# A change to a kernel

A Trainium2 kernel in Tile for eight cores. Each change is traced through the code before it is run; then its result is given, and at the end why.

## The inputs

From the reference program:

~~~python
D_MODEL = 2048
BATCH = 1
SEQ = 256
DEPTH = 1
CTX_LEN = 256
GRID_W = 64
MIX_WIDTH = D_MODEL
HYENA_WIDTH = MIX_WIDTH // 2
HYENA_GROUPS = 8
HYENA_PROJ = 3 * HYENA_WIDTH
FILTER_BANDS = 16
FILTER_EMB = 1 + 2 * FILTER_BANDS
FILTER_HIDDEN = 64
FILTER_TARGET = 1e-2
FILTER_FAST_PCT = 0.3
FILTER_SLOW_PCT = 1.5
GLA_HEADS = 8
GLA_DV = (MIX_WIDTH - HYENA_WIDTH) // GLA_HEADS
GLA_DK = GLA_DV // 2
GLA_QK = GLA_HEADS * GLA_DK
GLA_V = GLA_HEADS * GLA_DV
GLA_RANK = 16
GLA_GATE_TAU = 16.0
GLA_CHUNK = 64
GLA_STATE_COLS = GLA_QK + GLA_V + 2 * GLA_RANK
GLA_PROJ = GLA_STATE_COLS + GLA_QK + GLA_V
IN_WIDTH = HYENA_PROJ + GLA_PROJ
D_FF = 5632
NORM_EPS = 1e-6
kernel_name = 'hybrid_hyena_gla_dit_block'
~~~

The reference program's inputs, by name, type and shape, before any split over the cores:

~~~text
x: bfloat16 [1, 256, 2048]
c: bfloat16 [1, 2048]
ctx: bfloat16 [1, 256, 2048]
c_ctx: bfloat16 [2048]
w_mod: bfloat16 [1, 2048, 12288]
b_mod: bfloat16 [1, 12288]
g_attn: bfloat16 [1, 2048]
w_in: bfloat16 [1, 2048, 6176]
hy_conv: bfloat16 [1, 3, 3072]
hy_w1: bfloat16 [1, 33, 64]
hy_b1: bfloat16 [1, 64]
hy_freq: bfloat16 [1, 64]
hy_w2: bfloat16 [1, 64, 64]
hy_b2: bfloat16 [1, 64]
hy_w3: bfloat16 [1, 64, 2048]
hy_bias: bfloat16 [1, 1024]
hy_out_g: bfloat16 [1, 1024]
gla_wg_f: bfloat16 [1, 16, 512]
gla_bg_f: bfloat16 [1, 512]
gla_wg_b: bfloat16 [1, 16, 512]
gla_bg_b: bfloat16 [1, 512]
gla_out_g: bfloat16 [1, 128]
w_out: bfloat16 [1, 2048, 2048]
g_ffn: bfloat16 [1, 2048]
ffn_w_up: bfloat16 [1, 2048, 11264]
ffn_conv: bfloat16 [1, 3, 3, 5632]
ffn_w_down: bfloat16 [1, 5632, 2048]
g_final: bfloat16 [2048]
~~~

## The kernel

This version passes the check below. Parts that the changes do not touch are left out, as marked.

~~~python
import numpy as np
import ml_dtypes
import concourse.bass as bass
from concourse import mybir
from concourse.replica_groups import get_hbm_peer
BF = mybir.dt.bfloat16
F32 = mybir.dt.float32
U8 = mybir.dt.uint8
ACT = mybir.ActivationFunctionType
ALU = mybir.AluOpType
CORES = ("core_a", "core_b", "hbm")
SLICES = ("hbm", "core_a", "core_b")
GROUPS = [list(range(8))]
EPS = 1e-6
SIGMA = [4 * (r % 2) + r // 2 for r in range(8)]
PE_CONV = (4, 5)
def input_shard_spec():
    last = lambda n, ax: (None,) * (n - 1) + (ax,)
    return {
        "x": last(3, "hbm"),
        "ctx": last(3, "hbm"),
        "w_in": (None, "hbm", None),
        "g_attn": last(2, SLICES),
        "g_ffn": last(2, SLICES),
        "g_final": last(1, SLICES),
        "w_out": last(3, SLICES),
        "hy_bias": last(2, CORES),
        "hy_out_g": last(2, CORES),
        "gla_wg_f": last(3, CORES),
        "gla_bg_f": last(2, CORES),
        "gla_wg_b": last(3, CORES),
        "gla_bg_b": last(2, CORES),
        "ffn_conv": last(4, CORES),
        "ffn_w_down": (None, CORES, None),
    }
def _constants():
    bf = ml_dtypes.bfloat16
    n = np.arange(128)
    ident = np.eye(128)
    ones = np.full((128, 128), 1.0 / 128)
    small = np.concatenate([ident, ones], axis=1).astype(bf)
    j = np.arange(256)[:, None]
    f = np.arange(256)[None, :]
    ang = 2 * np.pi * j * (f + 0.5) / 512
    def tiles(a):
        return a.reshape(2, 128, 256).transpose(1, 0, 2).reshape(128, 512)
    dft = np.concatenate([tiles(np.cos(ang)), tiles(np.sin(ang)), tiles(np.cos(ang).T), tiles(np.sin(ang).T)], axis=1).astype(bf)
    mask = (n[:, None] <= n[None, :]).astype(np.uint8)
    mask = np.concatenate([mask, mask], axis=1)
    pos = np.arange(256, dtype=np.float64)
    t = pos / 255
    bands = np.arange(1, 17)
    a2 = (2 * np.pi / 256) * pos[:, None] * bands[None, :]
    z = np.concatenate([t[:, None], np.cos(a2), np.sin(a2)], axis=1).astype(np.float32)
    deltas = np.abs(np.linspace(np.log(1e-2) / 1.5, np.log(1e-2) / 0.3, 1024))
    decay = np.exp(-t[:, None] * deltas[None, :])
    fwd = decay.reshape(2, 128, 8, 128)
    bwd = decay.copy()
# ... lines 59 to 69 left out
def kernel(tc, ins, outs):
# ... lines 71 to 76 left out
    c_zt = nc.inline_tensor(zt_np, name="c_zt")
    c_pcore = nc.inline_tensor(pcore_np, name="c_pcore")
    c_f32 = nc.inline_tensor(f32_np, name="c_f32")
    V, S, G, P, SP = nc.vector, nc.scalar, nc.gpsimd, nc.tensor, nc.sync
    pid_s, pid_g, pid_v, pid_a = SP.partition_id(), G.partition_id(), V.partition_id(), S.partition_id()
# ... lines 82 to 86 left out
    with tc.sbuf_pool(name="sb", bufs=1) as sb, tc.psum_pool(name="ps", bufs=4) as pp, tc.manual_schedule():
        BUFS = {"s16": 3, "s8": 7, "s4": 6, "t2": 6, "t1": 10, "tu": 6}
        def st(shape, dt=BF, name=None, tag=None):
            if tag is None:
                return sb.tile(shape, dt, name=name)
            return sb.tile(shape, dt, name=name, tag=tag, bufs=BUFS[tag])
        def bank(dt=F32, name="bank"):
            return pp.tile([128, 512 if dt == F32 else 1024], dt, name=name, tag="bank", bufs=4)
        def big(name):
            return pp.tile([128, 2, 512], F32, name=name, tag="big", bufs=2)
        def after(later, first):
            tc.add_manual_dep(later.ins, first.ins.name, mybir.DependencyInfo(mybir.DependencyClass.Sync, mybir.DependencyReason.DATA))
        queue = []
        def load(dst, src, depth=4, gate=None):
            d = SP.dma_start(out=dst, in_=src)
            if gate is not None:
                after(d, gate)
            if len(queue) >= depth:
                after(d, queue[-depth])
            queue.append(d)
            return d
        def flat(ap, p="p a b -> p (a b)"):
            return ap.rearrange(p)
        S.preload_act_table_set("silu_and_others")
        crow = st([32, 128], name="crow")
        S.dma_start(out=crow[0:16, :], in_=ins["c"].rearrange("a (k p) -> (a k) p", p=128))
        S.dma_start(out=crow[16:32, :], in_=ins["c_ctx"].rearrange("(k p) -> k p", p=128))
        csm = st([128, 256], name="csm")
        S.dma_start(out=csm[:], in_=c_small[:, :])
        ident, ones = csm[:, 0:128], csm[:, 128:256]
        xr = ins["x"].rearrange("a (t p) d -> p (a t) d", p=128)
        cr = ins["ctx"].rearrange("a (t p) d -> p (a t) d", p=128)
        cin = st([128, 2, 1024], name="cin", tag="s4")
        xin = st([128, 2, 1024], name="xin", tag="s4")
        for dst, src in ((cin, cr), (xin, xr)):
            for t in range(2):
                load(dst[:, t, :], src[:, t, :], 8)
        wm1 = st([128, 16, 2, 256], name="wm1", tag="s16")
        wmod = ins["w_mod"].rearrange("a (k p) (s n) -> p (a k) s n", p=128, s=6)
        def load_mod(dst, sec, k0, k1, depth=4, gate=None):
            return load(dst, wmod[:, k0:k1, sec, bass.ds(slice_s, 256)], depth, gate)
        for s in (0, 1):
            load_mod(wm1[:, 0:8, s, :], s, 0, 8)
        zt = st([33, 256], F32, name="zt", tag="t1")
        G.dma_start(out=zt[:], in_=c_zt[:, :])
        w1b = st([33, 64], name="w1b")
        G.dma_start(out=w1b[:], in_=ins["hy_w1"].rearrange("a k n -> (a k) n"))
        fvec = st([64, 3], name="fvec")
        with nc.allow_non_contiguous_dma("64 element vectors"):
            for i, nm in enumerate(("hy_b1", "hy_freq", "hy_b2")):
                G.dma_start(out=fvec[:, i:i + 1], in_=ins[nm].rearrange("a n -> n a"))
        w2b = st([64, 64], name="w2b")
        G.dma_start(out=w2b[:], in_=ins["hy_w2"].rearrange("a k n -> (a k) n"))
        cf = st([128, 129], F32, name="cf")
        G.dma_start(out=cf[:], in_=c_f32[:, :])
        identf, epst = cf[:, 0:128], cf[:, 128:129]
        bmod = st([1, 6, 256], name="bmod")
        G.dma_start(out=bmod[:], in_=ins["b_mod"].rearrange("a (s n) -> a s n", s=6)[:, :, bass.ds(slice_g, 256)])
        rowa = st([4, 128], name="rowa")
        G.dma_start(out=rowa[0:2, :], in_=ins["g_attn"].rearrange("a (j p) -> (a j) p", p=128))
        G.dma_start(out=rowa[2:4, :], in_=ins["g_ffn"].rearrange("a (j p) -> (a j) p", p=128))
        w3b = st([64, 2, 128], name="w3b")
        w3r = ins["hy_w3"].rearrange("a k (s n) -> (a k) s n", s=2)
        G.dma_start(out=w3b[:], in_=w3r[:, :, bass.ds(pid_g * 128, 128)])
        onesr = st([1, 128], name="onesr")
        V.memset(onesr[:], 1.0)
        onesf = st([8, 128], F32, name="onesf")
        V.memset(onesf[:], 1.0 / 2048)
        wg = st([32, 128], name="wg")
        V.memset(wg[:], 0.0)
        zb = st([128, 64], name="zb")
        V.memset(zb[:], 0.0)
        zer = st([128, 512], F32, name="zer", tag="t2")
# ... lines 160 to 164 left out
        sqv = st([128, 1024], name="sqv", tag="t2")
        def square(col, src, eng):
            if eng is S:
                return S.activation(sqj[:], src, ACT.Square, accum_out=ssq[:, col:col + 1])
            return V.scalar_tensor_tensor(sqv[:], src, 1.0, src, ALU.mult, ALU.mult, accum_out=ssq[:, col:col + 1])
        pc = bank(BF)
        P.transpose(pc[:, 0:32], crow[:], ident[0:32, 0:32])
        sc = st([128, 32], name="sc")
        square(0, cin[:, 0, :], S)
        square(1, cin[:, 1, :], V)
        S.activation(sc[:], pc[:, 0:32], ACT.Silu)
        square(2, xin[:, 0, :], S)
        last_sq = square(3, xin[:, 1, :], V)
        w1f = st([33, 64], F32, name="w1f")
        V.tensor_copy(w1f[:], w1b[:])
        fv = st([64, 3], F32, name="fv")
        V.tensor_copy(fv[:], fvec[:])
        frq = st([64, 1], F32, name="frq")
        V.tensor_scalar(frq[:], fv[:, 1:2], float(1.0 / (2 * np.pi)), None, ALU.mult)
        w2f = st([64, 64], F32, name="w2f")
        V.tensor_copy(w2f[:], w2b[:])
        MAGIC = 12582912.0
        def sine(dst, src, bias):
            u = st([64, 256], F32, name="su", tag="t1")
            r = st([64, 256], F32, name="sr", tag="t1")
            V.tensor_scalar(u[:], src, bias, frq[:], ALU.add, ALU.mult)
            V.tensor_scalar(r[:], u[:], MAGIC, None, ALU.add)
            V.tensor_scalar(r[:], r[:], MAGIC, None, ALU.subtract)
            V.tensor_tensor(u[:], u[:], r[:], ALU.subtract)
            S.activation(dst, u[:], ACT.Sin, scale=6.283185)
        f1 = st([64, 256], F32, name="f1", tag="t1")
        f2 = st([64, 256], F32, name="f2", tag="t1")
        pf1 = bank()
        P.matmul(pf1[0:64, 0:256], lhsT=w1f[:], rhs=zt[:], start=True, stop=True)
        sine(f1[:], pf1[0:64, 0:256], fv[:, 0:1])
        pf2 = bank()
        P.matmul(pf2[0:64, 0:256], lhsT=w2f[:], rhs=f1[:], start=True, stop=True)
        sine(f2[:], pf2[0:64, 0:256], fv[:, 2:3])
        S.preload_act_table_set("natural_log_exp_and_others")
        modall = st([128, 8, 8], F32, name="modall")
        ssall = st([128, 8, 4], F32, name="ssall")
        mine = st([128, 2, 4], F32, name="mine")
        xT = {k: st([128, 8, 256], name="xT" + k, tag="s4") for k in ("c", "x")}
        with tc.collective(replica_groups=GROUPS, shared_outs=[modall[:], ssall[:]], sems=2) as cc:
            inc0 = cc.remote_dma_broadcast_einops(ssall[:], ssq[:], remote_sem=cc.sems[0], repeat="R p f -> S p R f")
            cc.wait_inc(cc.sems[0], inc0, acquire=[ssall[:]])
            for s in (0, 1):
                load_mod(wm1[:, 8:16, s, :], s, 8, 16, gate=last_sq)
            w3f = st([64, 256], F32, name="w3f", tag="t1")
            V.tensor_copy(w3f[:], flat(w3b[:]))
            prA = bank(BF)
            P.transpose(prA[:, 0:4], rowa[:], ident[0:4, 0:4])
            prm = st([128, 4], F32, name="prm")
            V.tensor_copy(prm[:], prA[:, 0:4])
            pm = bank(name="pm")
            def gemv(k0, k1):
                for k in range(k0, k1):
                    for b in range(4):
                        P.matmul(pm[:, 2 * b:2 * b + 2], lhsT=wm1[:, k, b // 2, (b % 2) * 128:(b % 2 + 1) * 128], rhs=sc[:, k:k + 17:16], start=(k == 0 and b == 0), stop=False, skip_group_check=True)
            gemv(0, 8)
            sst = st([128, 4], F32, name="sst")
            V.tensor_tensor(sst[:], ssall[:, 0, :], ssall[:, 1, :], ALU.add)
            rst = st([128, 4], F32, name="rst")
            S.activation(rst[:], sst[:], ACT.Ln, scale=1.0 / 2048, bias=epst)
            S.activation(rst[:], rst[:], ACT.Exp, scale=-0.5)
            def normalise(key, src, t, col, eng):
                V.tensor_scalar(src[:, t, :], src[:, t, :], rst[:, col:col + 1], None, ALU.mult)
                pb = bank(BF)
                for k in range(8):
                    P.transpose(pb[:, k * 128:(k + 1) * 128], src[:, t, k * 128:(k + 1) * 128], ident)
                dst = xT[key][:, :, t * 128:(t + 1) * 128]
                if eng is S:
                    S.activation(dst, pb[:].rearrange("p (k n) -> p k n", k=8), ACT.Copy)
                else:
                    V.tensor_copy(dst, pb[:].rearrange("p (k n) -> p k n", k=8))
            normalise("c", cin, 0, 0, S)
            normalise("c", cin, 1, 1, V)
            gemv(8, 16)
            for b in range(4):
                P.matmul(pm[:, 2 * b:2 * b + 2], lhsT=bmod[:, b // 2, (b % 2) * 128:(b % 2 + 1) * 128], rhs=onesr[:, 0:2], start=False, stop=(b == 3), skip_group_check=True)
            V.tensor_copy(mine[:, :, 2:4], pm[:, 0:4].rearrange("p (j c) -> p j c", j=2))
            for j in range(2):
                last_mine = V.tensor_scalar(mine[:, j, 0:2], pm[:, 4 + 2 * j:6 + 2 * j], 1.0, prm[:, j:j + 1], ALU.add, ALU.mult)
            inc1 = cc.remote_dma_broadcast_einops(modall[:], flat(mine[:]), remote_sem=cc.sems[1], repeat="R p f -> S p R f")
            cc.wait_inc(cc.sems[1], inc1, acquire=[modall[:]])
            normalise("x", xin, 0, 2, S)
            normalise("x", xin, 1, 3, V)
        win = ins["w_in"].rearrange("a (k p) n -> p (a k) n", p=128)
        wA = st([128, 8, 416], name="wA", tag="s16")
        wQ = st([128, 8, 384], name="wQ")
        wH = st([128, 3, 8, 256], name="wH", tag="s16")
        def load_in(dst, col, step, width, gate=None, split=1):
            n = 8 // split
            for k in range(0, 8, n):
                src = win[:, k:k + n, bass.ds(q_s * step + col, width)] if step else win[:, k:k + n, col:col + width]
                load(dst[:, k:k + n, :], src, gate=gate)
        load_in(wA[:, :, 0:128], 3072, 128, 128)
        load_in(wA[:, :, 128:384], 3584, 256, 256, gate=last_mine, split=2)
# ... lines 263 to 271 left out
        xsl = st([128, 2, 256], name="xsl")
        load(xsl[:], xr[:, :, bass.ds(q_s * 256, 256)])
        wO = st([128, 16, 256], name="wO", tag="s8")
        wor = ins["w_out"].rearrange("a (k p) n -> p (a k) n", p=128)
        for k in (8, 12, 0, 4):
            load(wO[:, k:k + 4, :], wor[:, k:k + 4, :])
        wm2 = {}
        for s in (2, 4, 3):
            wm2[s] = st([128, 16, 256], name="wm2_%d" % s, tag="s8")
            for k in range(0, 16, 4):
                load_mod(wm2[s][:, k:k + 4, :], s, k, k + 4)
        pcore = st([128, 768], name="pcore")
        G.dma_start(out=pcore[:], in_=c_pcore[bass.ds(pid_g, 1), :, :].rearrange("a p n -> p (a n)"))
        dec = pcore[:, 0:512].rearrange("p (t n) -> p t n", t=2)
        qsel, ksel = pcore[:, 512:640], pcore[:, 640:768]
        G.dma_start(out=wg[0:16, 0:64], in_=ins["gla_wg_f"].rearrange("a k n -> (a k) n"))
        G.dma_start(out=wg[16:32, 64:128], in_=ins["gla_wg_b"].rearrange("a k n -> (a k) n"))
        rowb = st([12, 128], name="rowb")
        G.dma_start(out=rowb[0:9, :], in_=ins["hy_conv"].rearrange("a k (s n) -> (a k s) n", s=3)[:, bass.ds(pid_g * 128, 128)])
        G.dma_start(out=rowb[9:10, :], in_=ins["hy_out_g"][:, :])
        G.dma_start(out=rowb[10:11, :], in_=ins["gla_out_g"][:, :])
        G.dma_start(out=rowb[11:12, 0:64], in_=ins["gla_bg_f"][:, :])
        G.dma_start(out=rowb[11:12, 64:128], in_=ins["gla_bg_b"][:, :])
        msel = st([128, 4, 8], F32, name="msel")
        V.tensor_copy(msel[:], modall[:].rearrange("p (q e) f -> p q e f", e=2)[:, :, bass.ds(my_v, 1), :].rearrange("p q e f -> p q (e f)"))
        for key, o in (("c", 1), ("x", 0)):
            for k in range(8):
                q, j = k // 2, k % 2
                V.tensor_scalar(xT[key][:, k, :], xT[key][:, k, :], msel[:, q, 4 * j + o:4 * j + o + 1], msel[:, q, 4 * j + 2 + o:4 * j + 3 + o], ALU.mult, ALU.add)
        cx, xx = xT["c"], xT["x"]
        payA = st([128, 2, 224], name="payA")
        payB = st([128, 2, 160], name="payB")
        payQ = st([128, 512], name="payQ")
        payG = st([128, 256], name="payG")
        payH = st([128, 3, 256], name="payH")
        recA = st([128, 2, 224], name="recA")
        recB = st([128, 2, 160], name="recB")
        recQ = st([128, 512], name="recQ")
        recG = st([128, 256], name="recG")
        recH = [st([128, 256], name="recH%d" % s) for s in range(3)]
# ... lines 312 to 314 left out
        with tc.collective(replica_groups=GROUPS, shared_outs=[a[:] for a in mixer_outs], sems=9) as cc:
            def swap(dst, src, sem):
                for arm in tc.SwitchCoreId([mybir.EngineType.Pool]):
                    pr = get_hbm_peer(arm.pa)
                    cc.remote_dma(dst, src, remote_sem=cc.sems[sem], pid=pr.peer_pid, routing_id=pr.peer_routing_id, dma_engine_mask=pr.peer_dma_mask)
                cc.wait_inc(cc.sems[sem], 16, acquire=[dst])
            def gather(dst, src, sem):
                inc = cc.remote_dma_broadcast_einops(dst, src, remote_sem=cc.sems[sem], repeat="R p f -> S p R f")
                cc.wait_inc(cc.sems[sem], inc, acquire=[dst])
            mem = lambda ap, i: ap.rearrange("p t (m n) -> p t m n", m=2)[:, :, bass.ds(i, 1), :].rearrange("p t m n -> p t (m n)")
            pc_ = big("pctx")
            for k in range(8):
                for t in range(2):
                    P.matmul(pc_[:, t, 0:416], lhsT=cx[:, k, t * 128:(t + 1) * 128], rhs=wA[:, k, :], start=(k == 0), stop=(k == 7))
            S.activation(payA[:, :, 0:64], mem(pc_[:, :, 0:128], peer_a), ACT.Copy)
            S.activation(payA[:, :, 64:192], mem(pc_[:, :, 128:384], peer_a), ACT.Copy)
            S.activation(payA[:, :, 192:224], pc_[:, :, 384:416], ACT.Copy)
            swap(recA[:], payA[:], 0)
            px_ = big("pxvr")
            for k in range(8):
                for t in range(2):
                    P.matmul(px_[:, t, 0:288], lhsT=xx[:, k, t * 128:(t + 1) * 128], rhs=wA[:, k, 128:416], start=(k == 0), stop=(k == 7))
            S.activation(payB[:, :, 0:128], mem(px_[:, :, 0:256], peer_a), ACT.Copy)
            S.activation(payB[:, :, 128:160], px_[:, :, 256:288], ACT.Copy)
            swap(recB[:], payB[:], 1)
            ckv = st([128, 2, 192], name="ckv")
            xv = st([128, 2, 128], name="xv")
            rs = st([128, 4, 32], name="rs")
            V.tensor_tensor(rs[:, 2:4, :], pc_[:, :, 384:416], recA[:, :, 192:224], ALU.add)
            V.tensor_tensor(ckv[:, :, 0:64], mem(pc_[:, :, 0:128], my_v), recA[:, :, 0:64], ALU.add)
            V.tensor_tensor(ckv[:, :, 64:192], mem(pc_[:, :, 128:384], my_v), recA[:, :, 64:192], ALU.add)
            V.tensor_tensor(rs[:, 0:2, :], px_[:, :, 256:288], recB[:, :, 128:160], ALU.add)
            V.tensor_tensor(xv[:], mem(px_[:, :, 0:256], my_v), recB[:, :, 0:128], ALU.add)
# ... lines 348 to 352 left out
            swap(recQ[:], payQ[:], 2)
            def pair_features(w):
                ph = bank()
                for m in range(2):
                    for k in range(8):
                        P.matmul(ph[:, m * 256:(m + 1) * 256], lhsT=w[:, k, m * 128:(m + 1) * 128], rhs=xx[:, k, :], start=(k == 0), stop=(k == 7))
                return ph
            def part(ph, i):
                return ph[:].rearrange("p (m n) -> p m n", m=2)[:, bass.ds(i, 1), :].rearrange("p m n -> p (m n)")
            p_g = pair_features(wQ[:, :, 128:384])
# ... lines 363 to 383 left out
            cvs = {}
            def hyena_in(s):
                ph = pair_features(wH[:, s, :, :])
                S.activation(payH[:, s, :], part(ph, peer_a), ACT.Copy)
                swap(recH[s][:], payH[:, s, :], 4 + s)
                return ph
            def hyena_conv(s, ph):
                u = st([128, 256], F32, name="u%d" % s, tag="tu")
                V.tensor_tensor(u[:], part(ph, my_v), recH[s][:], ALU.add)
                t = st([128, 256], F32, name="cv%d" % s, tag="tu")
                S.activation(t[:], u[:], ACT.Copy, scale=tap(s, 1))
                V.scalar_tensor_tensor(t[:, 1:256], u[:, 0:255], tap(s, 0), t[:, 1:256], ALU.mult, ALU.add)
                V.scalar_tensor_tensor(t[:, 0:255], u[:, 1:256], tap(s, 2), t[:, 0:255], ALU.mult, ALU.add)
                cvs[s] = t
# ... lines 398 to 402 left out
            A = st([128, 512], F32, name="A", tag="t2")
# ... lines 404 to 460 left out
            for c in range(2):
                lo, hi = slice(c * 128, c * 128 + 64), slice(c * 128 + 64, (c + 1) * 128)
                al = slice(c * 128, (c + 1) * 128)
                F, B = slice(0, 64), slice(64, 128)
# ... lines 465 to 527 left out
            V.tensor_tensor(gs[:], gs[:], eg[:], ALU.mult)
            def group_rstd(src, nm):
                sq = st([128, 256], name="sq" + nm, tag="t1")
                S.activation(sq[:], src, ACT.Square)
                pn = bank()
                P.matmul(pn[:, 0:256], lhsT=ones, rhs=sq[:], start=True, stop=True)
                r = st([128, 256], F32, name="r" + nm, tag="t1")
                S.activation(r[:], pn[:, 0:256], ACT.Ln, bias=epst)
                S.activation(r[:], r[:], ACT.Exp, scale=-0.5)
                return r
# ... lines 538 to 573 left out
        for h in range(2):
# ... lines 575 to 596 left out
            xsT = st([128, 2, 256], name="xsT")
            S.activation(xsT[:], pxt[:, 0:512].rearrange("p (j n) -> p j n", j=2), ACT.Copy)
            pcw = bank(BF)
            for i in range(6):
                m = 128 if i < 5 else 64
                P.transpose(pcw[0:m, i * 10:i * 10 + 9], crw[:, i * 128:i * 128 + m], ident[0:9, 0:9])
            cw = st([128, 6, 9], F32, name="cw")
# ... lines 604 to 606 left out
            for half, w0 in ((1, 8), (0, 0)):
                for j in range(2):
                    for R in range(8):
                        P.matmul(pO[j][:, 0:256], lhsT=wO[:, w0 + R, j * 128:(j + 1) * 128], rhs=yall[half][:, R, :], start=(half == 1 and R == 0), stop=(half == 0 and R == 7))
        x1T = st([128, 2, 256], F32, name="x1T", tag="t2")
        sq1 = st([128, 2, 256], name="sq1", tag="t1")
        hall = [st([128, 8, 258], name="hall%d" % j, tag="s4") for j in range(2)]
        ssa = st([8, 256], F32, name="ssa", tag="t1")
        ssm = st([1, 256], F32, name="ssm", tag="t1")
        V.tensor_copy(hm[:, :, 256], mod2[:, 2, :])
        with tc.collective(replica_groups=GROUPS, shared_outs=[hall[0][:], hall[1][:], ssa[:]], sems=3) as cc:
            incs = []
            pss = bank()
            for j in range(2):
                V.scalar_tensor_tensor(x1T[:, j, :], pO[j][:, 0:256], mod2[:, 0, j:j + 1], xsT[:, j, :], ALU.mult, ALU.add)
                V.tensor_scalar(hm[:, j, 0:256], x1T[:, j, :], mod2[:, 1, j:j + 1], None, ALU.mult)
                incs.append(cc.remote_dma_broadcast_einops(hall[j][:], hm[:, j, :], remote_sem=cc.sems[j], repeat="R p f -> S p R f"))
# ... lines 624 to 626 left out
            incs.append(cc.remote_dma_broadcast_einops(ssa[:], ssm[:], remote_sem=cc.sems[2], repeat="R p f -> S (R p) f"))
            for i, dst in enumerate((hall[0], hall[1], ssa)):
                cc.wait_inc(cc.sems[i], incs[i], acquire=[dst[:]])
        wdn = ins["ffn_w_down"].rearrange("a r n -> (a r) n")
        wD = [st([128, 2, 2048], name="wD%d" % i, tag="s8") for i in range(3)]
        wGf = st([128, 16, 256], name="wGf", tag="s8")
        for i in range(6):
            m = 128 if i < 5 else 64
            load(wD[i // 2][0:m, i % 2, :], wdn[i * 128:i * 128 + m, :])
        for k in range(0, 16, 8):
            load_mod(wGf[:, k:k + 8, :], 5, k, k + 8)
        dg = st([128, 18, 128], name="dg", tag="s8")
        for n_, i in enumerate(PE_CONV):
            m = 128 if i < 5 else 64
            for t in range(9):
                V.tensor_scalar(dg[0:m, n_ * 9 + t, 0:m], ident[0:m, 0:m], cw[0:m, i, t:t + 1], None, ALU.mult)
        prs = bank()
        P.matmul(prs[:, 0:256], lhsT=onesf[:], rhs=ssa[:], start=True, stop=True)
        r2 = st([128, 256], F32, name="r2")
        S.activation(r2[:], prs[:, 0:256], ACT.Ln, bias=epst)
        S.activation(r2[:], r2[:], ACT.Exp, scale=-0.5)
        x1k = st([128, 2, 256], F32, name="x1k", tag="t2")
        px = bank()
        for t in range(2):
            for j in range(2):
                P.transpose(px[:, t * 256 + j * 128:t * 256 + (j + 1) * 128], x1T[:, j, t * 128:(t + 1) * 128], identf)
        S.activation(x1k[:], px[:].rearrange("p (t n) -> p t n", t=2), ACT.Copy)
        S.preload_act_table_set("silu_and_others")
        hid = []
        def up(i, sec, dst, m):
            n = 0
            for j in range(2):
                for R in range(8):
                    k = 2 * SIGMA[R] + j
                    if i < 2:
                        lhsT = wUA[:, k, sec, i * 128:(i + 1) * 128]
                    else:
                        lhsT = wUB[k // 8][:, k % 8, sec, (i - 2) * 128:(i - 2) * 128 + m]
                    P.matmul(dst, lhsT=lhsT, rhs=hall[j][:, R, 0:257], start=(n == 0), stop=(n == 15))
                    n += 1
        def ffn_tile(i):
            m = 128 if i < 5 else 64
            pa = bank()
            up(i, 0, pa[0:m, 0:257], m)
            pu = bank()
            up(i, 1, pu[0:m, 0:257], m)
            ab = sb.tile([128, 2], F32, name="ab", tag="ab", bufs=3)
            V.tensor_copy(ab[0:m, 0:1], pa[0:m, 256:257])
            V.tensor_copy(ab[0:m, 1:2], pu[0:m, 256:257])
            at = st([128, 256], F32, name="at", tag="tu")
            an = sb.tile([128, 4, 64], BF, name="an", tag="an", bufs=2)
            V.tensor_tensor(at[0:m, :], pa[0:m, 0:256], r2[0:m, :], ALU.mult)
            S.activation(an[0:m].rearrange("p r c -> p (r c)"), at[0:m, :], ACT.Identity, bias=ab[0:m, 0:1])
            ut = st([128, 256], F32, name="ut", tag="tu")
            V.tensor_tensor(ut[0:m, :], pu[0:m, 0:256], r2[0:m, :], ALU.mult)
            sl_ = st([128, 256], F32, name="sl_", tag="tu")
            taps = []
            for tp in (4, 0, 1, 2, 3, 5, 6, 7, 8):
                dr, dc = tp // 3 - 1, tp % 3 - 1
                r0, r1 = max(0, -dr), 4 - max(0, dr)
                c0, c1 = max(0, -dc), 64 - max(0, dc)
                taps.append((tp, (slice(0, m), slice(r0, r1), slice(c0, c1)), (slice(0, m), slice(r0 + dr, r1 + dr), slice(c0 + dc, c1 + dc))))
            if i in PE_CONV:
                pcv = bank()
                pcr = pcv[:, 0:256].rearrange("p (r c) -> p r c", r=4)
                n0 = PE_CONV.index(i) * 9
                for n_, (tp, o, s) in enumerate(taps):
                    P.matmul(pcr[o], lhsT=dg[0:m, n0 + tp, 0:m], rhs=an[s], start=(n_ == 0), stop=(n_ == 8), skip_group_check=True)
                S.activation(sl_[0:m, :], pcv[0:m, 0:256], ACT.Silu)
            else:
                acc = st([128, 256], F32, name="acc", tag="tu")
                accr = acc[:].rearrange("p (r c) -> p r c", r=4)
                S.activation(accr[0:m], an[0:m], ACT.Copy, scale=cw[0:m, i, 4:5])
                for tp, o, s in taps[1:]:
                    V.scalar_tensor_tensor(accr[o], an[s], cw[0:m, i, tp:tp + 1], accr[o], ALU.mult, ALU.add)
                S.activation(sl_[0:m, :], acc[0:m, :], ACT.Silu)
            h = st([128, 256], name="hid%d" % i)
            V.scalar_tensor_tensor(h[0:m, :], ut[0:m, :], ab[0:m, 1:2], sl_[0:m, :], ALU.add, ALU.mult)
            hid.append(h)
        for i in range(6):
            ffn_tile(i)
        S.preload_act_table_set("natural_log_exp_and_others")
        pay = [st([128, 8, 256], name="pay%d" % t, tag="s4") for t in range(2)]
        rcv = [st([128, 8, 256], name="rcv%d" % t, tag="s4") for t in range(2)]
        gfb = st([128, 256], F32, name="gfb")
        with tc.collective(replica_groups=GROUPS, shared_outs=[r[:] for r in rcv], sems=2) as cc:
            for t in range(2):
                if t == 0:
                    b2 = [big("acc0"), big("acc1")]
                    accs = [b2[c // 2][:, c % 2, :] for c in range(4)]
                else:
                    accs = [bank()[:] for _ in range(4)]
                for i in range(6):
                    m = 128 if i < 5 else 64
                    for c in range(4):
                        P.matmul(accs[c], lhsT=hid[i][0:m, t * 128:(t + 1) * 128], rhs=wD[i // 2][0:m, i % 2, c * 512:(c + 1) * 512], start=(i == 0), stop=(i == 5))
                for c in range(4):
                    s0 = 2 * ((2 * c) % 4) + c // 2
                    dst, src = pay[t][:, s0:s0 + 3:2, :], accs[c].rearrange("p (a n) -> p a n", a=2)
                    if c % 2 == 0:
                        S.activation(dst, src, ACT.Copy)
                    else:
                        V.tensor_copy(dst, src)
                inc = cc.remote_dma_broadcast_einops(rcv[t][:], pay[t][:], remote_sem=cc.sems[t], rearrange="R p S f -> S p R f")
                cc.wait_inc(cc.sems[t], inc, acquire=[rcv[t][:]])
                if t == 0:
                    pgf = bank()
                    for k in range(16):
                        P.matmul(pgf[:, 0:256], lhsT=sc[:, k:k + 1].to_broadcast([128, 128]), rhs=wGf[:, k, :], start=(k == 0), stop=False)
                    P.matmul(pgf[:, 0:256], lhsT=onesr[:], rhs=bmod[:, 5, :], start=False, stop=True)
                    S.activation(gfb[:], pgf[:, 0:256], ACT.Copy)
        fa = [st([128, 8, 256], name="fa%d" % t, tag="s4") for t in range(2)]
        sa_ = [st([128, 8, 1], F32, name="sa_%d" % t) for t in range(2)]
        with tc.collective(replica_groups=GROUPS, shared_outs=[a[:] for a in fa + sa_], sems=4) as cc:
            incs = []
            for t in range(2):
                pd = bank()
                for R in range(8):
                    P.matmul(pd[:, 0:256], lhsT=ident, rhs=rcv[t][:, R, :], start=(R == 0), stop=(R == 7))
                x2 = st([128, 256], F32, name="x2_%d" % t, tag="t1")
                V.tensor_tensor(x2[:], pd[:, 0:256], gfb[:], ALU.mult)
                V.tensor_tensor(x2[:], x2[:], x1k[:, t, :], ALU.add)
                j2 = st([128, 256], name="j2_%d" % t, tag="t1")
                s2 = st([128, 1], F32, name="s2_%d" % t)
                S.activation(j2[:], x2[:], ACT.Square, accum_out=s2[:])
# ... lines 752 to 758 left out
        for t in range(2):
            tot = st([128, 1], F32, name="tot%d" % t)
            V.tensor_reduce(tot[:], sa_[t][:], mybir.AxisListType.XY, ALU.add)
            S.activation(tot[:], tot[:], ACT.Ln, scale=1.0 / 2048, bias=epst)
            S.activation(tot[:], tot[:], ACT.Exp, scale=-0.5)
            ot = st([128, 8, 256], name="ot%d" % t, tag="s4")
            V.tensor_scalar(ot[:].rearrange("p (e q) c -> p q e c", e=2), fa[t][:].rearrange("p (q e) c -> p q e c", e=2), tot[:], None, ALU.mult)
            SP.dma_start(out=out[0, t * 128:(t + 1) * 128, :], in_=ot[:].rearrange("p r c -> p (r c)"))
~~~

## The check

Each version is built for the chip and then run in the instruction-level simulator with its race detector on. The run must end, and the outputs must be finite and agree with the reference within bounds. A version can fail by a data race, a semaphore race, a deadlock, NaN or inf, wrong values, a read of memory that it has not written, or a refusal by the build. The simulator fills memory that was never written with NaN and refuses most reads of bytes that still belong to an earlier tile. Tile gives a tile its slot at its first write; tiles of one tag take their slots in the order in which the code first writes them, while other ready work may be reordered; a deadlock over slots is found when the kernel is built.

## Change 1, to the kernel above

~~~diff
--- before.py
+++ after.py
@@ -13,7 +13,7 @@
 GROUPS = [list(range(8))]
 EPS = 1e-6
 SIGMA = [4 * (r % 2) + r // 2 for r in range(8)]
-PE_CONV = (4, 5)
+PE_CONV = (2, 4, 5)
 def input_shard_spec():
     last = lambda n, ax: (None,) * (n - 1) + (ax,)
     return {
@@ -127,16 +127,6 @@
             return load(dst, wmod[:, k0:k1, sec, bass.ds(slice_s, 256)], depth, gate)
         for s in (0, 1):
             load_mod(wm1[:, 0:8, s, :], s, 0, 8)
-        zt = st([33, 256], F32, name="zt", tag="t1")
-        G.dma_start(out=zt[:], in_=c_zt[:, :])
-        w1b = st([33, 64], name="w1b")
-        G.dma_start(out=w1b[:], in_=ins["hy_w1"].rearrange("a k n -> (a k) n"))
-        fvec = st([64, 3], name="fvec")
-        with nc.allow_non_contiguous_dma("64 element vectors"):
-            for i, nm in enumerate(("hy_b1", "hy_freq", "hy_b2")):
-                G.dma_start(out=fvec[:, i:i + 1], in_=ins[nm].rearrange("a n -> n a"))
-        w2b = st([64, 64], name="w2b")
-        G.dma_start(out=w2b[:], in_=ins["hy_w2"].rearrange("a k n -> (a k) n"))
         cf = st([128, 129], F32, name="cf")
         G.dma_start(out=cf[:], in_=c_f32[:, :])
         identf, epst = cf[:, 0:128], cf[:, 128:129]
@@ -145,9 +135,6 @@
         rowa = st([4, 128], name="rowa")
         G.dma_start(out=rowa[0:2, :], in_=ins["g_attn"].rearrange("a (j p) -> (a j) p", p=128))
         G.dma_start(out=rowa[2:4, :], in_=ins["g_ffn"].rearrange("a (j p) -> (a j) p", p=128))
-        w3b = st([64, 2, 128], name="w3b")
-        w3r = ins["hy_w3"].rearrange("a k (s n) -> (a k) s n", s=2)
-        G.dma_start(out=w3b[:], in_=w3r[:, :, bass.ds(pid_g * 128, 128)])
         onesr = st([1, 128], name="onesr")
         V.memset(onesr[:], 1.0)
         onesf = st([8, 128], F32, name="onesf")
@@ -175,31 +162,6 @@
         S.activation(sc[:], pc[:, 0:32], ACT.Silu)
         square(2, xin[:, 0, :], S)
         last_sq = square(3, xin[:, 1, :], V)
-        w1f = st([33, 64], F32, name="w1f")
-        V.tensor_copy(w1f[:], w1b[:])
-        fv = st([64, 3], F32, name="fv")
-        V.tensor_copy(fv[:], fvec[:])
-        frq = st([64, 1], F32, name="frq")
-        V.tensor_scalar(frq[:], fv[:, 1:2], float(1.0 / (2 * np.pi)), None, ALU.mult)
-        w2f = st([64, 64], F32, name="w2f")
-        V.tensor_copy(w2f[:], w2b[:])
-        MAGIC = 12582912.0
-        def sine(dst, src, bias):
-            u = st([64, 256], F32, name="su", tag="t1")
-            r = st([64, 256], F32, name="sr", tag="t1")
-            V.tensor_scalar(u[:], src, bias, frq[:], ALU.add, ALU.mult)
-            V.tensor_scalar(r[:], u[:], MAGIC, None, ALU.add)
-            V.tensor_scalar(r[:], r[:], MAGIC, None, ALU.subtract)
-            V.tensor_tensor(u[:], u[:], r[:], ALU.subtract)
-            S.activation(dst, u[:], ACT.Sin, scale=6.283185)
-        f1 = st([64, 256], F32, name="f1", tag="t1")
-        f2 = st([64, 256], F32, name="f2", tag="t1")
-        pf1 = bank()
-        P.matmul(pf1[0:64, 0:256], lhsT=w1f[:], rhs=zt[:], start=True, stop=True)
-        sine(f1[:], pf1[0:64, 0:256], fv[:, 0:1])
-        pf2 = bank()
-        P.matmul(pf2[0:64, 0:256], lhsT=w2f[:], rhs=f1[:], start=True, stop=True)
-        sine(f2[:], pf2[0:64, 0:256], fv[:, 2:3])
         S.preload_act_table_set("natural_log_exp_and_others")
         modall = st([128, 8, 8], F32, name="modall")
         ssall = st([128, 8, 4], F32, name="ssall")
@@ -210,8 +172,19 @@
             cc.wait_inc(cc.sems[0], inc0, acquire=[ssall[:]])
             for s in (0, 1):
                 load_mod(wm1[:, 8:16, s, :], s, 8, 16, gate=last_sq)
-            w3f = st([64, 256], F32, name="w3f", tag="t1")
-            V.tensor_copy(w3f[:], flat(w3b[:]))
+            zt = st([33, 256], F32, name="zt", tag="t1")
+            G.dma_start(out=zt[:], in_=c_zt[:, :])
+            w1b = st([33, 64], name="w1b")
+            G.dma_start(out=w1b[:], in_=ins["hy_w1"].rearrange("a k n -> (a k) n"))
+            fvec = st([64, 3], name="fvec")
+            with nc.allow_non_contiguous_dma("64 element vectors"):
+                for i, nm in enumerate(("hy_b1", "hy_freq", "hy_b2")):
+                    G.dma_start(out=fvec[:, i:i + 1], in_=ins[nm].rearrange("a n -> n a"))
+            w2b = st([64, 64], name="w2b")
+            G.dma_start(out=w2b[:], in_=ins["hy_w2"].rearrange("a k n -> (a k) n"))
+            w3b = st([64, 2, 128], name="w3b")
+            w3r = ins["hy_w3"].rearrange("a k (s n) -> (a k) s n", s=2)
+            G.dma_start(out=w3b[:], in_=w3r[:, :, bass.ds(pid_g * 128, 128)])
             prA = bank(BF)
             P.transpose(prA[:, 0:4], rowa[:], ident[0:4, 0:4])
             prm = st([128, 4], F32, name="prm")
@@ -227,8 +200,9 @@
             rst = st([128, 4], F32, name="rst")
             S.activation(rst[:], sst[:], ACT.Ln, scale=1.0 / 2048, bias=epst)
             S.activation(rst[:], rst[:], ACT.Exp, scale=-0.5)
+            def scale_rows(src, t, col):
+                V.tensor_scalar(src[:, t, :], src[:, t, :], rst[:, col:col + 1], None, ALU.mult)
             def normalise(key, src, t, col, eng):
-                V.tensor_scalar(src[:, t, :], src[:, t, :], rst[:, col:col + 1], None, ALU.mult)
                 pb = bank(BF)
                 for k in range(8):
                     P.transpose(pb[:, k * 128:(k + 1) * 128], src[:, t, k * 128:(k + 1) * 128], ident)
@@ -237,8 +211,8 @@
                     S.activation(dst, pb[:].rearrange("p (k n) -> p k n", k=8), ACT.Copy)
                 else:
                     V.tensor_copy(dst, pb[:].rearrange("p (k n) -> p k n", k=8))
-            normalise("c", cin, 0, 0, S)
-            normalise("c", cin, 1, 1, V)
+            scale_rows(cin, 0, 0)
+            scale_rows(cin, 1, 1)
             gemv(8, 16)
             for b in range(4):
                 P.matmul(pm[:, 2 * b:2 * b + 2], lhsT=bmod[:, b // 2, (b % 2) * 128:(b % 2 + 1) * 128], rhs=onesr[:, 0:2], start=False, stop=(b == 3), skip_group_check=True)
@@ -247,8 +221,13 @@
                 last_mine = V.tensor_scalar(mine[:, j, 0:2], pm[:, 4 + 2 * j:6 + 2 * j], 1.0, prm[:, j:j + 1], ALU.add, ALU.mult)
             inc1 = cc.remote_dma_broadcast_einops(modall[:], flat(mine[:]), remote_sem=cc.sems[1], repeat="R p f -> S p R f")
             cc.wait_inc(cc.sems[1], inc1, acquire=[modall[:]])
+            scale_rows(xin, 0, 2)
+            scale_rows(xin, 1, 3)
+            normalise("c", cin, 0, 0, S)
+            normalise("c", cin, 1, 1, V)
             normalise("x", xin, 0, 2, S)
             normalise("x", xin, 1, 3, V)
+            S.preload_act_table_set("silu_and_others")
         win = ins["w_in"].rearrange("a (k p) n -> p (a k) n", p=128)
         wA = st([128, 8, 416], name="wA", tag="s16")
         wQ = st([128, 8, 384], name="wQ")
@@ -299,6 +278,34 @@
                 q, j = k // 2, k % 2
                 V.tensor_scalar(xT[key][:, k, :], xT[key][:, k, :], msel[:, q, 4 * j + o:4 * j + o + 1], msel[:, q, 4 * j + 2 + o:4 * j + 3 + o], ALU.mult, ALU.add)
         cx, xx = xT["c"], xT["x"]
+        w1f = st([33, 64], F32, name="w1f")
+        V.tensor_copy(w1f[:], w1b[:])
+        fv = st([64, 3], F32, name="fv")
+        V.tensor_copy(fv[:], fvec[:])
+        frq = st([64, 1], F32, name="frq")
+        V.tensor_scalar(frq[:], fv[:, 1:2], float(1.0 / (2 * np.pi)), None, ALU.mult)
+        w2f = st([64, 64], F32, name="w2f")
+        V.tensor_copy(w2f[:], w2b[:])
+        MAGIC = 12582912.0
+        def sine(dst, src, bias):
+            u = st([64, 256], F32, name="su", tag="t1")
+            r = st([64, 256], F32, name="sr", tag="t1")
+            V.tensor_scalar(u[:], src, bias, frq[:], ALU.add, ALU.mult)
+            V.tensor_scalar(r[:], u[:], MAGIC, None, ALU.add)
+            V.tensor_scalar(r[:], r[:], MAGIC, None, ALU.subtract)
+            V.tensor_tensor(u[:], u[:], r[:], ALU.subtract)
+            S.activation(dst, u[:], ACT.Sin, scale=6.283185)
+        f1 = st([64, 256], F32, name="f1", tag="t1")
+        f2 = st([64, 256], F32, name="f2", tag="t1")
+        pf1 = bank()
+        P.matmul(pf1[0:64, 0:256], lhsT=w1f[:], rhs=zt[:], start=True, stop=True)
+        sine(f1[:], pf1[0:64, 0:256], fv[:, 0:1])
+        pf2 = bank()
+        P.matmul(pf2[0:64, 0:256], lhsT=w2f[:], rhs=f1[:], start=True, stop=True)
+        sine(f2[:], pf2[0:64, 0:256], fv[:, 2:3])
+        w3f = st([64, 256], F32, name="w3f", tag="t1")
+        V.tensor_copy(w3f[:], flat(w3b[:]))
+        S.preload_act_table_set("natural_log_exp_and_others")
         payA = st([128, 2, 224], name="payA")
         payB = st([128, 2, 160], name="payB")
         payQ = st([128, 512], name="payQ")
@@ -635,7 +642,7 @@
             load(wD[i // 2][0:m, i % 2, :], wdn[i * 128:i * 128 + m, :])
         for k in range(0, 16, 8):
             load_mod(wGf[:, k:k + 8, :], 5, k, k + 8)
-        dg = st([128, 18, 128], name="dg", tag="s8")
+        dg = st([128, 27, 128], name="dg", tag="s8")
         for n_, i in enumerate(PE_CONV):
             m = 128 if i < 5 else 64
             for t in range(9):
@@ -664,21 +671,27 @@
                         lhsT = wUB[k // 8][:, k % 8, sec, (i - 2) * 128:(i - 2) * 128 + m]
                     P.matmul(dst, lhsT=lhsT, rhs=hall[j][:, R, 0:257], start=(n == 0), stop=(n == 15))
                     n += 1
-        def ffn_tile(i):
+        def up_tile(i):
             m = 128 if i < 5 else 64
             pa = bank()
             up(i, 0, pa[0:m, 0:257], m)
             pu = bank()
             up(i, 1, pu[0:m, 0:257], m)
+            return pa, pu
+        def evacuate(i, pa, pu):
+            m = 128 if i < 5 else 64
             ab = sb.tile([128, 2], F32, name="ab", tag="ab", bufs=3)
-            V.tensor_copy(ab[0:m, 0:1], pa[0:m, 256:257])
-            V.tensor_copy(ab[0:m, 1:2], pu[0:m, 256:257])
+            S.activation(ab[0:m, 0:1], pa[0:m, 256:257], ACT.Copy)
+            S.activation(ab[0:m, 1:2], pu[0:m, 256:257], ACT.Copy)
             at = st([128, 256], F32, name="at", tag="tu")
             an = sb.tile([128, 4, 64], BF, name="an", tag="an", bufs=2)
             V.tensor_tensor(at[0:m, :], pa[0:m, 0:256], r2[0:m, :], ALU.mult)
             S.activation(an[0:m].rearrange("p r c -> p (r c)"), at[0:m, :], ACT.Identity, bias=ab[0:m, 0:1])
             ut = st([128, 256], F32, name="ut", tag="tu")
             V.tensor_tensor(ut[0:m, :], pu[0:m, 0:256], r2[0:m, :], ALU.mult)
+            return ab, an, ut
+        def conv_gate(i, ab, an, ut):
+            m = 128 if i < 5 else 64
             sl_ = st([128, 256], F32, name="sl_", tag="tu")
             taps = []
             for tp in (4, 0, 1, 2, 3, 5, 6, 7, 8):
@@ -687,12 +700,12 @@
                 c0, c1 = max(0, -dc), 64 - max(0, dc)
                 taps.append((tp, (slice(0, m), slice(r0, r1), slice(c0, c1)), (slice(0, m), slice(r0 + dr, r1 + dr), slice(c0 + dc, c1 + dc))))
             if i in PE_CONV:
-                pcv = bank()
-                pcr = pcv[:, 0:256].rearrange("p (r c) -> p r c", r=4)
+                pcv = bank()[:, 0:256] if i == 5 else big("pconv")[:, 0, 0:256]
+                pcr = pcv.rearrange("p (r c) -> p r c", r=4)
                 n0 = PE_CONV.index(i) * 9
                 for n_, (tp, o, s) in enumerate(taps):
                     P.matmul(pcr[o], lhsT=dg[0:m, n0 + tp, 0:m], rhs=an[s], start=(n_ == 0), stop=(n_ == 8), skip_group_check=True)
-                S.activation(sl_[0:m, :], pcv[0:m, 0:256], ACT.Silu)
+                S.activation(sl_[0:m, :], pcv[0:m, :], ACT.Silu)
             else:
                 acc = st([128, 256], F32, name="acc", tag="tu")
                 accr = acc[:].rearrange("p (r c) -> p r c", r=4)
@@ -703,9 +716,13 @@
             h = st([128, 256], name="hid%d" % i)
             V.scalar_tensor_tensor(h[0:m, :], ut[0:m, :], ab[0:m, 1:2], sl_[0:m, :], ALU.add, ALU.mult)
             hid.append(h)
+        prev = None
         for i in range(6):
-            ffn_tile(i)
-        S.preload_act_table_set("natural_log_exp_and_others")
+            cur = up_tile(i)
+            if prev is not None:
+                conv_gate(i - 1, *evacuate(i - 1, *prev))
+            prev = cur
+        last = evacuate(5, *prev)
         pay = [st([128, 8, 256], name="pay%d" % t, tag="s4") for t in range(2)]
         rcv = [st([128, 8, 256], name="rcv%d" % t, tag="s4") for t in range(2)]
         gfb = st([128, 256], F32, name="gfb")
@@ -718,6 +735,8 @@
                     accs = [bank()[:] for _ in range(4)]
                 for i in range(6):
                     m = 128 if i < 5 else 64
+                    if t == 0 and i == 4:
+                        conv_gate(5, *last)
                     for c in range(4):
                         P.matmul(accs[c], lhsT=hid[i][0:m, t * 128:(t + 1) * 128], rhs=wD[i // 2][0:m, i % 2, c * 512:(c + 1) * 512], start=(i == 0), stop=(i == 5))
                 for c in range(4):
@@ -730,6 +749,7 @@
                 inc = cc.remote_dma_broadcast_einops(rcv[t][:], pay[t][:], remote_sem=cc.sems[t], rearrange="R p S f -> S p R f")
                 cc.wait_inc(cc.sems[t], inc, acquire=[rcv[t][:]])
                 if t == 0:
+                    S.preload_act_table_set("natural_log_exp_and_others")
                     pgf = bank()
                     for k in range(16):
                         P.matmul(pgf[:, 0:256], lhsT=sc[:, k:k + 1].to_broadcast([128, 128]), rhs=wGf[:, k, :], start=(k == 0), stop=False)
~~~

### Trace

1. Hunks in order.
- `PE_CONV` becomes (2, 4, 5).
- The filter loads (`zt`, `w1b`, `fvec`, `w2b`, `w3b`) move from the kernel start into the first collective, after the wait on `cc.sems[0]`. `zt` has tag t1.
- `w1f` through `f2`, and `w3f`, move after the xT modulation (tags t1 and bank).
- `normalise` loses its scaling. `scale_rows` does that: for `cin` before `gemv(8, 16)`, for `xin` after the send of `mine`. All four transposes follow.
- ACT sets: silu is preloaded at the end of collective 1, natural_log after `w3f`.
- `dg` grows to 27 rows (tag s8).
- `ffn_tile` splits into `up_tile`, `evacuate`, `conv_gate`. The `ab` copies move to ScalarE, and `pcv` uses tag big for tiles 2 and 4.
- The loop is staggered by one tile. `conv_gate(5)` runs inside the down-projection at t=0, i=4.
- The natural_log preload moves after the send of `rcv[0]`.

2. Does `dg` still fit and index correctly? 27·128·2 = 6912 bytes per partition, while `wO` with the same tag is 16·256·2 = 8192, so the slot does not grow. The fill index `n_ * 9 + t` covers 0..8 for tile 2, 9..17 for tile 4, 18..26 for tile 5. `n0 = PE_CONV.index(i) * 9` gives 0, 9, 18. For tile 5, m = 64 on both the fill and the read. Every byte read is written by `V.tensor_scalar(dg[0:m, ...])`. Closed.

3. Filter loads: is anything read before it is loaded? `w1b`, `fvec`, `w2b`, `w3b`, `zt` are DMA destinations inside the collective, and the readers `V.tensor_copy(w1f[:], w1b[:])` and so on come later in the code, on the same tile objects. Tile derives those waits. Could the Pool queue hang? Its order is: broadcast of `ssq`, wait on sems[0], seven loads, broadcast of `mine`, wait on sems[1]. The loads need nothing from the second broadcast, and `mine` needs none of the filter tiles. Every core runs the same order, so no cycle forms. The names `zt` and `w3b` have no printed reader between the old and new places; lines 263 to 271 and 312 to 314 are left out and stay unjudged.

4. Tag t1, 10 slots. Printed first writes up to `w3f` are now `zt`, su, sr, `f1`, su, sr, `f2`, `w3f`: eight, formerly `zt`, su, sr, `f1`, su, sr, `f2`, `w3f` as well, since `w3f` already came after `f2`. The relative order is identical. Each su/sr dies at its Sin, `zt` at pf1, `f1` at pf2. Only `f2` and `w3f` stay live to the filter. `sqj` may sit in the omitted lines; its uses end earlier. No slot waits on a later write here.

5. PSUM tag bank, 4 slots, front part. Order: `pc`, `prA`, `pm`, four `pb`, `pf1`, `pf2`. `pm` stays live from `gemv(0, 8)` through `last_mine`. The first `pb` is the fourth tile and finds a slot; the second needs `pc`, freed by the Silu into `sc`; the third needs `prA`, freed by `prm`; the fourth needs `pm`, whose readers on VectorE are emitted before the transposes. `pf1` then needs a `pb` drained by its copy into `xT`, emitted earlier. No wait points forward.

6. Is each block scaled exactly once before its transpose? Calls are (cin,0,0), (cin,1,1), (xin,0,2), (xin,1,3), each followed later by the matching `normalise`, which keeps `col` unused. `rst` is written by Ln then Exp before the first call. In-place write after the squares of the same rows: Tile tracks that, and `rst` itself depends on `ssall`, which depends on the squares. VectorE order is cin scaling, `mine`, xin scaling; `mine` needs `pm`, and `pm` needs only `wm1`, `sc`, `bmod`, `onesr`. No circle. The s4 first writes stay cin, xin, xTc, xTx.

7. Activation tables. The Trainium skill warns that a function absent from the active set gives a wrong result without a fault. Printed sequence on ScalarE: silu set, Silu, natural_log set, Ln/Exp for `rst`, Copy, silu set, two Sin, natural_log set. Sin followed the silu preload in the old text also, and that page says the back end puts a load before each activation that needs one. In the FFN: silu set, then Identity, Copy and Silu through `conv_gate(5)`, then natural_log, then the later Ln/Exp. `conv_gate(5)` is emitted at i=4 of t=0, ahead of the preload after the send. No Silu comes after it.

8. FFN loop by hand, bank tag. i=0: pa0, pu0, no gate. i=1: pa1, pu1, then evacuate 0 and gate 0. Four banks are held at most; `prs` and `px` are drained by the r2 Ln and the `x1k` copy, both emitted earlier. i=2: pa2, pu2 reuse slots freed by evacuate 0. i=3: pa3, pu3 after evacuate 1; then gate 2 takes big for `pconv`, not bank. Had it taken bank, pa3, pu3 and the drained pa2, pu2 would still have left room. i=5: pa5, pu5, evacuate 4, gate 4 with big. Then `last = evacuate(5, *prev)` drains the last pair, and the tile-5 `pcv` finds a bank.

9. Tag big, 2 slots of two banks. pconv2 and pconv4 each write `[:, 0, 0:256]`, one bank. `acc0` and `acc1` follow: they need both slots, so acc1 (or acc0) waits for the Silu of pconv4, which is emitted before. PE order has conv 4 before any accs matmul. Could `conv_gate(5)` in the middle of the open accs groups destroy partial sums? By the Trainium skill's PSUM page, a `first_mm` clears only its own 2 KiB bank; `pcv` for tile 5 is in tag bank, disjoint from the big banks. The open sums keep their bits.

10. Convolution on tile 2. The first tap is 4, with dr = dc = 0, rows 0..4 and columns 0..64: all 256 columns are written with start, so all bits are set. The other eight taps add on subranges. Tap 0 outputs rows 1..4, columns 1..64 from rows 0..3, columns 0..63. Widths match. m = 128 for tiles 2 and 4. The operands `dg` and `an` are both bf16.

11. Tags tu (6), an (2), ab (3). First writes per tile remain at, ut, then acc if any, then sl_, since evacuate and gate of one tile stay adjacent. For tile 5 only accs work falls between, which uses none of these tags. `h` reads ut, ab, sl_, then all die. The `ab` copies on ScalarE read PSUM and write fp32 to SBUF, legal for that engine. VectorE reads the same bank in `at`; Tile serialises same-bank access by two engines.

12. List `hid`. Gates append 0..4 in the loop (i-1 for i = 1..5), and `conv_gate(5)` appends hid[5] at t=0 before the i=4 matmuls. `hid[i]` is indexed at i=5 only afterwards, and t=1 finds all six. Loop variables `i` and `t` are untouched by the call, since `conv_gate` has its own locals.

13. Tail banks: pcv5, then `pgf`, drained by `gfb`, then four banks for t=1. All four predecessors have readers emitted earlier. The s4 order of `pay`, `rcv`, `fa` is not altered, and each send still follows its own copies. No semaphore index or increment changes.

14. Weighing. No fault was found. The riskiest new access is the tile-5 convolution inside the open down-projection groups together with pconv sharing tag big; `bank()[:, 0:256] if i == 5 else big("pconv")[:, 0, 0:256]` closes it, since it keeps tile 5 out of the accumulators' banks. What remains open is the omitted lines and how the builder takes table preloads inside a collective. The forecast is that this version passes.

Verdict before the run: it passes the check (chance of passing: 85 in 100).

### Result

The version passed the check.

## Why change 1 passed

A near version deadlocked:

~~~text
concourse.bass_interp.DeadlockException: Deadlock detected!
Tile pconv_5141 (needed by I-5142, InstMatmult from kernel.py::707) is waiting for a slot of tag 'big' of pool 'ps' (bufs=2); all of that tag's slots are held by acc0_5122, acc1_5123.
If the tiles on a line above must be live at the same time, raise bufs= for their tag or give some of them another tag.
Core 0, ins I-5143, InstMatmult from kernel.py::707 deadlocked waiting for instruction I-5142, InstMatmult from kernel.py::707 to start in instruction I-5143
Core 0, ins I-5144, InstMatmult from kernel.py::707 deadlocked waiting for instruction I-5143, InstMatmult from kernel.py::707 to start in instruction I-5144
[cut]
~~~

From that version to this one:

~~~diff
--- before.py
+++ after.py
@@ -701,10 +701,10 @@
                 taps.append((tp, (slice(0, m), slice(r0, r1), slice(c0, c1)), (slice(0, m), slice(r0 + dr, r1 + dr), slice(c0 + dc, c1 + dc))))
             if i in PE_CONV:
-                pcv = big("pconv")
-                pcr = pcv[:, 0, 0:256].rearrange("p (r c) -> p r c", r=4)
+                pcv = bank()[:, 0:256] if i == 5 else big("pconv")[:, 0, 0:256]
+                pcr = pcv.rearrange("p (r c) -> p r c", r=4)
                 n0 = PE_CONV.index(i) * 9
                 for n_, (tp, o, s) in enumerate(taps):
                     P.matmul(pcr[o], lhsT=dg[0:m, n0 + tp, 0:m], rhs=an[s], start=(n_ == 0), stop=(n_ == 8), skip_group_check=True)
-                S.activation(sl_[0:m, :], pcv[0:m, 0, 0:256], ACT.Silu)
+                S.activation(sl_[0:m, :], pcv[0:m, :], ACT.Silu)
             else:
                 acc = st([128, 256], F32, name="acc", tag="tu")
~~~

The place most easily broken is `conv_gate(5, *last)`, which now runs at t == 0, i == 4, while `acc0` and `acc1` are open. The two tiles named in `b2 = [big("acc0"), big("acc1")]` take both slots of tag big (bufs=2) at their first matmuls. Neither is released until its two column sums are complete and copied into `pay[0]`, and the last matmul of each sum reads `hid[5]`, which `conv_gate(5)` itself produces from its convolution.

`pcv = bank()[:, 0:256] if i == 5 else big("pconv")[:, 0, 0:256]` breaks that circle. Tile 5's convolution takes a slot of tag bank, and `last = evacuate(5, *prev)` has already emitted the readers that free `pa` and `pu`. Tiles 2 and 4 may use big because both are gated, and their Silu is emitted, before `acc0` and `acc1` are first written.

The near version had `pcv = big("pconv")` for every tile of `PE_CONV`. Its message says that pconv_5141 waits for a slot of tag big held by acc0_5122 and acc1_5123, and those can end only after that convolution.

The deciding rule, from the code and the message, is that a tile needs a slot whose holders can finish without it. In the earlier kernel `ffn_tile(5)` ended before the accumulators began, and `pcv` was always a `bank()`.

On a chip. No chip run of this version is shown, and a pass in the simulator leaves that open.

The trace in hindsight. The forecast was right. Steps 8 and 9 decided it: step 8 shows that after `evacuate(5, *prev)` the tile-5 `pcv` finds a bank, and step 9 that pconv2 and pconv4 are read before the accumulators need both big slots.

Step 3 is false in "Its order is: broadcast of `ssq`, wait on sems[0], seven loads, broadcast of `mine`, wait on sems[1]". Here `cc.wait_inc` without `block_collective=True` executes nothing on Pool; later accesses of `ssall` and `modall` wait. The count of seven loads is right, and no cycle forms either way.

Step 4 is inexact in "Each su/sr dies at its Sin": only su is read there, while sr is last read by the subtraction `V.tensor_tensor(u[:], u[:], r[:], ALU.subtract)` before it. This frees sr earlier and changes nothing in the forecast.

The pass settles for the simulator step 14's open doubt about preloads inside a collective, and the left-out lines of step 3.

To carry over. When work is moved inside an open accumulation, check that each PSUM tile it first writes there comes from a tag whose slots are not all held by accumulators that need its result to finish.
